# A change to a kernel

A Trainium2 kernel in Tile. Each change is traced through the code before it is run; then its result is given, and at the end why.

## The reference

~~~python
import math
import jax, jax.numpy as jnp
from jax import lax
import numpy as np
D_MODEL = 1024
BATCH = 1
SEQ = 512
DEPTH = 1
D_MIX = D_MODEL
HEAD_DIM = 64
SB_HEADS = 8
SB_WIDTH = SB_HEADS * HEAD_DIM
SG_HEADS = 8
SG_WIDTH = SG_HEADS * HEAD_DIM
D_IN = 3 * SB_WIDTH + 2 * SG_WIDTH
CHUNK = 128
Q_BLOCK = 128
N_GROUPS = 4
EXPERTS_PER_GROUP = 8
TOP_K = 2
D_EXPERT = 512
EPS = 1e-6
kernel_name = "hymba_style_stickbreak_sgmlp_hiermoe"
def rmsnorm(x, g):
    xf = x.astype(jnp.float32)
    y = xf * lax.rsqrt(jnp.mean(xf * xf, axis=-1, keepdims=True) + EPS)
    return (y * g.astype(jnp.float32)).astype(x.dtype)
def stick_breaking_attention(q, k, v):
    B, S, H, Dh = q.shape
    nb = S // Q_BLOCK
    scale = 1.0 / math.sqrt(Dh)
    k = k.transpose(0, 2, 1, 3)
    v = v.transpose(0, 2, 1, 3)
    q_blocks = q.transpose(0, 2, 1, 3).reshape(B, H, nb, Q_BLOCK, Dh).transpose(2, 0, 1, 3, 4)
    key_pos = jnp.arange(S)
    def one_block(args):
        qb, blk = args
        z = jnp.einsum('bhqd,bhkd->bhqk', qb, k).astype(jnp.float32) * scale
        q_pos = blk * Q_BLOCK + jnp.arange(Q_BLOCK)
        mask = key_pos[None, :] < q_pos[:, None]
        log_beta = jax.nn.log_sigmoid(z)
        log_1m_beta = jnp.where(mask, jax.nn.log_sigmoid(-z), 0.0)
        after = lax.cumsum(log_1m_beta, axis=log_1m_beta.ndim - 1, reverse=True) - log_1m_beta
        a = jnp.where(mask, jnp.exp(log_beta + after), 0.0)
        return jnp.einsum('bhqk,bhkd->bhqd', a.astype(v.dtype), v)
    out = lax.map(one_block, (q_blocks, jnp.arange(nb)))
    return out.transpose(1, 0, 3, 2, 4).reshape(B, S, H * Dh)
def chunked_spatial_gating(u, vg, sg_norm_g, w_spatial, b_spatial):
    B, S, _ = u.shape
    nc = S // CHUNK
    u = jax.nn.gelu(u)
    vg = rmsnorm(jax.nn.gelu(vg), sg_norm_g)
    vg = vg.reshape(B, nc, CHUNK, SG_HEADS, HEAD_DIM)
    causal = jnp.tril(jnp.ones((CHUNK, CHUNK), dtype=w_spatial.dtype))
    w_masked = w_spatial * causal[None]
    mixed = jnp.einsum('hts,bcshd->bcthd', w_masked, vg) + b_spatial.T[None, None, :, :, None]
    return u * mixed.reshape(B, S, SG_WIDTH)
def hierarchical_moe(x, w_router_group, b_router_group, w_router_expert, b_router_expert,
                     w_gate, w_up, w_down):
    B, S, D = x.shape
    xt = x.reshape(-1, D)
    n = xt.shape[0]
    g_logits = (xt @ w_router_group).astype(jnp.float32) + b_router_group.astype(jnp.float32)
    g_probs = jax.nn.softmax(g_logits, axis=-1)
    g_idx = jnp.argmax(g_logits, axis=-1)
    g_onehot = jax.nn.one_hot(g_idx, N_GROUPS, dtype=jnp.float32)
    g_weight = jnp.sum(g_probs * g_onehot, axis=-1)
    e_logits_all = jnp.einsum('nd,gde->nge', xt, w_router_expert).astype(jnp.float32) \
        + b_router_expert.astype(jnp.float32)[None]
    e_logits = jnp.sum(e_logits_all * g_onehot[:, :, None], axis=1)
    e_probs = jax.nn.softmax(e_logits, axis=-1)
    top_p, top_i = lax.top_k(e_probs, TOP_K)
    top_p = top_p / jnp.sum(top_p, axis=-1, keepdims=True)
    e_w = jnp.sum(jax.nn.one_hot(top_i, EXPERTS_PER_GROUP, dtype=jnp.float32) * top_p[..., None], axis=1)
    combine = (g_onehot[:, :, None] * (g_weight[:, None] * e_w)[:, None, :]).astype(x.dtype)
    out = jnp.zeros((n, D), dtype=x.dtype)
    for g in range(N_GROUPS):
        h = jax.nn.silu(jnp.einsum('nd,edf->nef', xt, w_gate[g])) * jnp.einsum('nd,edf->nef', xt, w_up[g])
        out = out + jnp.einsum('nef,efd->nd', h * combine[:, g, :, None], w_down[g])
    return out.reshape(B, S, D)
def setup_inputs(seed: int = 0) -> dict:
    key = jax.random.key(seed)
    ks = jax.random.split(key, 20)
    f32 = jnp.float32
    nrm = lambda k, shape, s: jax.random.normal(k, shape, f32) * s
    gain = lambda k, shape: 1.0 + 0.02 * jax.random.normal(k, shape, f32)
    L, G, E = DEPTH, N_GROUPS, EXPERTS_PER_GROUP
    return {
        "x": jax.random.normal(ks[0], (BATCH, SEQ, D_MODEL), f32),
        "attn_norm_g": gain(ks[1], (L, D_MODEL)),
        "w_in": nrm(ks[2], (L, D_MODEL, D_IN), D_MODEL ** -0.5),
        "sg_norm_g": gain(ks[3], (L, SG_WIDTH)),
        "w_spatial": nrm(ks[4], (L, SG_HEADS, CHUNK, CHUNK), CHUNK ** -0.5),
        "b_spatial": gain(ks[5], (L, SG_HEADS, CHUNK)),
        "sb_out_norm_g": gain(ks[6], (L, SB_WIDTH)),
        "sg_out_norm_g": gain(ks[7], (L, SG_WIDTH)),
        "w_out": nrm(ks[8], (L, D_MIX, D_MODEL), D_MIX ** -0.5),
        "ffn_norm_g": gain(ks[9], (L, D_MODEL)),
        "w_router_group": nrm(ks[10], (L, D_MODEL, G), D_MODEL ** -0.5),
        "b_router_group": nrm(ks[11], (L, G), 0.01),
        "w_router_expert": nrm(ks[12], (L, G, D_MODEL, E), D_MODEL ** -0.5),
        "b_router_expert": nrm(ks[13], (L, G, E), 0.01),
        "w_gate": nrm(ks[14], (L, G, E, D_MODEL, D_EXPERT), D_MODEL ** -0.5),
        "w_up": nrm(ks[15], (L, G, E, D_MODEL, D_EXPERT), D_MODEL ** -0.5),
        "w_down": nrm(ks[16], (L, G, E, D_EXPERT, D_MODEL), D_EXPERT ** -0.5),
        "final_norm_g": gain(ks[17], (D_MODEL,)),
    }
def reference(x, attn_norm_g, w_in, sg_norm_g, w_spatial, b_spatial, sb_out_norm_g, sg_out_norm_g,
              w_out, ffn_norm_g, w_router_group, b_router_group, w_router_expert, b_router_expert,
              w_gate, w_up, w_down, final_norm_g):
    B, S, _ = x.shape
    h = x
    for layer in range(DEPTH):
        hn = rmsnorm(h, attn_norm_g[layer])
        proj = hn @ w_in[layer]
        q, k, v, u, vg = jnp.split(proj, [SB_WIDTH, 2 * SB_WIDTH, 3 * SB_WIDTH, 3 * SB_WIDTH + SG_WIDTH], axis=-1)
        shp = (B, S, SB_HEADS, HEAD_DIM)
        sb_out = stick_breaking_attention(q.reshape(shp), k.reshape(shp), v.reshape(shp))
        sg_out = chunked_spatial_gating(u, vg, sg_norm_g[layer], w_spatial[layer], b_spatial[layer])
        mixed = jnp.concatenate([rmsnorm(sb_out, sb_out_norm_g[layer]),
                                 rmsnorm(sg_out, sg_out_norm_g[layer])], axis=-1)
        h = h + mixed @ w_out[layer]
        hn = rmsnorm(h, ffn_norm_g[layer])
        h = h + hierarchical_moe(hn, w_router_group[layer], b_router_group[layer],
                                 w_router_expert[layer], b_router_expert[layer],
                                 w_gate[layer], w_up[layer], w_down[layer])
    return rmsnorm(h, final_norm_g)
_drawn_inputs = setup_inputs
def setup_inputs(seed=0):
    import zlib
    import numpy as np
    out = dict(_drawn_inputs(seed))
    spreads = {}
    factors = {'sg_norm_g': 5.018,
     'b_spatial': 3.899,
     'sb_out_norm_g': 3.166,
     'sg_out_norm_g': 4.167,
     'ffn_norm_g': 3.012,
     'b_router_group': 4.4,
     'b_router_expert': 4.963,
     'final_norm_g': 2.876}
    for name, (base, spread) in spreads.items():
        noise = np.random.default_rng([zlib.crc32(name.encode()), seed]).standard_normal(out[name].shape)
        drawn = base * np.exp(spread * noise) if base else spread * noise
        out[name] = __import__('jax').numpy.asarray(drawn.astype(out[name].dtype))
    for name, factor in factors.items():
        out[name] = (out[name] * factor).astype(out[name].dtype)
    return out
~~~

## The kernel

This version passes the check below. Parts that the changes do not touch are left out, as marked.

~~~python
from contextlib import ExitStack
import concourse.bass as bass
import concourse.tile as tile
from concourse import mybir
from concourse.masks import make_identity
from concourse._compat import with_exitstack
F32 = mybir.dt.float32
F32R = mybir.dt.float32r
BF = mybir.dt.bfloat16
I32 = mybir.dt.int32
AF = mybir.ActivationFunctionType
OP = mybir.AluOpType
AX = mybir.AxisListType
ET = mybir.EngineType
PS = bass.MemoryType.PSUM
DR = bass.MemoryType.DRAM
P = 128
T = 512
NCH = 4
D = 1024
KD = 8
NH = 8
E = 32
F = 512
EPS = 1e-6
BIG = 1.0e30
SLOTS = 96
SL0 = 48
SL2 = 64
SL1 = SLOTS - SL0
R0 = SLOTS - SL2
PAD = 4096.0
NRB = 2
NRC = 0
NSB = 8
# ... lines 36 to 42 stand in the diff
                 w_gate, w_up, w_down, fing, out, dbg=None):
    nc = tc.nc
    dma = nc.sync.dma_start
    def bcast(ap2d, cols):
# ... lines 47 to 53 stand in the diff
    xn_d = dram.tile([T, D], F32, name="xn_d")
# ... lines 55 to 65 stand in the diff
        if pool:
            nc.gpsimd.tensor_tensor(lo, src, hi.bitcast(F32), op=OP.subtract)
        else:
            nc.vector.tensor_tensor(lo, src, hi.bitcast(F32), op=OP.subtract)
        return hi, lo
    def mm3(ps, l, r, first, last):
        (lh, ll), (rh, rl) = l, r
        nc.tensor.matmul(ps, lh, rh, start=first, stop=False)
        nc.tensor.matmul(ps, lh, rl, start=False, stop=False)
        nc.tensor.matmul(ps, ll, rh, start=False, stop=last)
    fea_s, feb_s, xtp = ExitStack(), ExitStack(), ExitStack()
    fea = fea_s.enter_context(tc.tile_pool(name="fea", bufs=1))
    feb = feb_s.enter_context(tc.tile_pool(name="feb", bufs=1))
    xt = xtp.enter_context(tc.tile_pool(name="xtp", bufs=1, side="right")).tile([P, KD, T], F32, name="xt")
    gTs = per.tile([P, KD], F32, name="gTs")
# ... lines 81 to 112 left out
    nc.vector.scalar_tensor_tensor(sec, sec, 1.0, identf, op0=OP.mult, op1=OP.mult, accum_out=second)
# ... lines 114 to 122 left out
    def rsqrt(dst, ms, n, add=EPS):
        nc.vector.tensor_scalar(ms, ms, add, None, op0=OP.add)
        nc.gpsimd.tensor_tensor(dst, ms, mhalf[:, :n], op=OP.pow)
    xhi = fea.tile([P, KD, T], F32R, tag="mh", name="xhi")
    xlo = fea.tile([P, KD, T], F32R, tag="ml", name="xlo")
    def split_T(t_, i):
        return split_piece(wqk[t_][:, i], f"w{t_}_{i}")
    wq0 = split_T(0, 0)
    for k in range(KD):
        nc.scalar.activation(xhi[:, k], xt[:, k], AF.Copy, scale=gTs[:, k:k + 1])
        nc.vector.scalar_tensor_tensor(xlo[:, k], xt[:, k], gTs[:, k:k + 1], xhi[:, k].bitcast(F32),
                                       op0=OP.mult, op1=OP.subtract)
# ... lines 135 to 137 left out
    ucum = feb.tile([P, P], F32R, name="ucum")
    nc.vector.tensor_scalar(ucum, jp, 0.0, -1.0, op0=OP.is_le, op1=OP.mult)
    mones = feb.tile([P, P], F32R, name="mones")
    nc.vector.tensor_scalar(mones, jp, 0.0, -1.0, op0=OP.mult, op1=OP.add)
    cmask = feb.tile([P, P], BF, name="cmask")
    nc.vector.tensor_scalar(cmask, jp, 0.0, -BIG, op0=OP.is_le, op1=OP.mult)
    sggs = per.tile([P, NCH], F32, name="sggs")
    sbgs = per.tile([P, NCH], F32, name="sbgs")
    sogs = per.tile([P, NCH], F32, name="sogs")
    for t_, s_ in ((sggs, sgg), (sbgs, sbg), (sogs, sog)):
        dma(t_, s_)
    ms1 = per.tile([P, NCH], F32, name="ms1")
    rs1 = per.tile([P, NCH], F32, name="rs1")
    vgn = feb.tile([P, NCH, 512], F32, name="vgn")
    uT = feb.tile([P, NCH, T], F32, name="uT")
# ... lines 153 to 162 stand in the diff
        if ps is None:
            ps = mp.tile([P, T], F32, tag="mm", name=f"pT{t_}_{i}")
        for k in range(KD):
            mm3(ps, (w[:, k], wl[:, k]), (xhi[:, k], xlo[:, k]), k == 0, k == KD - 1)
        return ps
    def proj_R(i, evac):
        pieces = [split_piece(wrow[i][:, 2 * j:2 * j + 2], f"w{i}_{j}") for j in range(4)]
        for c in range(NCH):
            ps = mp.tile([P, 512], F32, tag="mm", name=f"pR{i}_{c}")
            ts_ = slice(c * P, (c + 1) * P)
            for k in range(KD):
                hi, lo = pieces[k // 2]
                mm3(ps, (xhi[:, k, ts_], xlo[:, k, ts_]), (hi[:, k % 2], lo[:, k % 2]), k == 0, k == KD - 1)
            evac(c, ps)
    OFF = {0: 0, 1: 512, 3: 896, 2: 1024}
    ZW = 1280
    st, QK = {}, {}
    def evac_qk(hp, nm, ps, scale):
        t = ap_.tile([P, T], F32, tag=nm, name=f"{nm}{hp}")
        nc.vector.scalar_tensor_tensor(t, ps, scale, rsB, op0=OP.mult, op1=OP.mult)
        hi = ap_.tile([P, T], F32R, tag=nm + "h", name=f"{nm}h{hp}")
        lo = ap_.tile([P, T], F32R, tag=nm + "l", name=f"{nm}l{hp}")
        nc.scalar.copy(hi, t)
        nc.vector.tensor_tensor(lo, t, hi.bitcast(F32), op=OP.subtract)
        QK[hp, nm] = (hi, lo)
# ... lines 188 to 191 left out
    def proj_qk0():
        zq = zp.tile([P, 3, T], F32, tag="z", name="zq")
        proj_T(0, 0, wq0, zq[:, 0])
        proj_T(0, 1, wk0, zq[:, 1])
        for c in range(NCH):
            if c % 2 == 0:
                nc.scalar.activation(vgn[:, 2:4].rearrange("p a b -> p (a b)"), h[:, c], AF.Square, scale=1.0 / 32.0, accum_out=ms1[:, c:c + 1])
            else:
                nc.vector.scalar_tensor_tensor(vgn[:, 0:2].rearrange("p a b -> p (a b)"), h[:, c], 1.0 / 1024.0,
                                               h[:, c], op0=OP.mult, op1=OP.mult, accum_out=ms1[:, c:c + 1])
# ... lines 202 to 207 left out
    def att_qk(hd):
        hp, r0 = hd // 2, (hd % 2) * 64
        z = zp.tile([P, 1536], F32, tag="z", name=f"z{hd}")
        (qh, ql), (kh, kl) = QK[hp, "q"], QK[hp, "k"]
        rs_ = slice(r0, r0 + 64)
        for c in range(NCH):
            zc = z[:, OFF[c]:OFF[c] + T - c * P]
            ks = slice(c * P, (c + 1) * P)
            for n, (kk, qq) in enumerate(((kh, qh), (kh, ql), (kl, qh))):
                nc.tensor.matmul(zc, kk[rs_, ks], qq[rs_, c * P:], start=n == 0 and c != 3, stop=False,
# ... lines 218 to 220 left out
        hi = ap_.tile([P, ZW], F32R, tag="shi", bufs=2, name=f"shi{hd}")
        lo = ap_.tile([P, ZW], F32R, tag="slo", name=f"slo{hd}")
# ... lines 223 to 226 left out
        nc.vector.scalar_tensor_tensor(t, zz, 0.0, t, op0=OP.max, op1=OP.add)
        nc.vector.tensor_copy(hi, t)
        nc.vector.tensor_tensor(lo, t, hi.bitcast(F32), op=OP.subtract)
        st[hd] = (z, t, hi, lo)
    def att_cum(hd):
        z, t, hi, lo = st[hd]
        for c in range(NCH):
            o = OFF[c]
            for cc in range(c, NCH):
# ... lines 236 to 238 left out
                nc.tensor.matmul(dst, lhs, hi[:, oo:oo + ww], start=False, stop=False, skip_group_check=True)
                nc.tensor.matmul(dst, lhs, lo[:, oo:oo + ww], start=False, stop=cc == NCH - 1,
                                 skip_group_check=True)
        nc.scalar.activation(t, z[:, :ZW], AF.Exp)
    def att_av(hp):
# ... lines 244 to 250 left out
        for r in range(2):
            nc.vector.tensor_copy(sbT[r * 64:r * 64 + 64, hp], st[2 * hp + r][0][r * 64:r * 64 + 64, :512])
    sqs, rsb = {}, {}
    def branch_sq(b, src, hp):
        if hp == 0:
            sqs[b] = feb.tile([P, T], F32, name=f"sq{b}")
            nc.scalar.activation(sqs[b], src[:, hp], AF.Square)
        else:
            t = feb.tile([P, T], F32, tag="sqt", bufs=2, name=f"sqt{b}_{hp}")
            nc.scalar.activation(t, src[:, hp], AF.Square)
            nc.gpsimd.tensor_tensor(sqs[b], sqs[b], t, op=OP.add)
    def branch_split(b, src, g, hp):
        nc.scalar.activation(mh[:, b * 4 + hp], src[:, hp], AF.Copy, scale=g[:, hp:hp + 1])
        nc.vector.scalar_tensor_tensor(ml[:, b * 4 + hp], src[:, hp], g[:, hp:hp + 1],
                                       mh[:, b * 4 + hp].bitcast(F32), op0=OP.mult, op1=OP.subtract)
    def branch_scale(b):
        pm = mp.tile([P, T], F32, tag="mm", name=f"pm{b}")
        for c in range(NCH):
            nc.tensor.matmul(pm[:, c:c + 1], sqs[b][:, c * P:(c + 1) * P], meanc, start=True, stop=True,
                             skip_group_check=True)
        msb = per.tile([P, NCH], F32, name=f"msb{b}")
        nc.vector.tensor_copy(msb, pm[:, :NCH])
        rsb[b] = per.tile([P, NCH], F32, name=f"rb{b}")
        rsqrt(rsb[b], msb, NCH)
    meanc = per.tile([P, 1], F32, name="meanc")
    nc.vector.memset(meanc, 1.0 / 512.0)
    wst = feb.tile([P, NH, P], F32, name="wst")
    bB = feb.tile([P, NCH, P], F32, name="bB")
    proj_qk0()
    proj_R(0, lambda c, ps: nc.scalar.activation(vr[:, c], ps, AF.Copy, scale=rs1[:, c:c + 1]))
    for hp in range(NCH):
        att_qk(2 * hp)
        att_qk(2 * hp + 1)
        att_cum(2 * hp)
        att_cum(2 * hp + 1)
        att_av(hp)
        branch_sq(0, sbT, hp)
        if hp < 3:
            if hp == 1:
                wqk[1] = raw_tile("wqk1").rearrange("p (b k c) -> p b k c", b=4, k=KD)
                for i in range(4):
# ... lines 292 to 297 stand in the diff
    load_wR(1)
    wqk[2] = raw_tile("wqk2").rearrange("p (b k c) -> p b k c", b=4, k=KD)
    for i in range(4):
        load_wT(2, i)
    tril = feb.tile([P, P], F32, name="tril")
    nc.gpsimd.tensor_scalar(tril, jp, 0.0, None, op0=OP.is_ge)
    dma(wst, wsT)
    nc.gpsimd.tensor_tensor(wst, wst, tril[:, None, :].to_broadcast([P, NH, P]), op=OP.mult)
    for r in range(2):
        dma(bB[r * 64:(r + 1) * 64], bass.AP(tensor=bsp.tensor, offset=bsp.offset + r * P,
                                             ap=[[0, 64], [2 * P, NCH], [1, P]]))
    W = {}
    nraw = [0]
    def load_w(e, i):
        t_ = raw_tile(f"r{e}_{i}", rings[nraw[0] % len(rings)])
        nraw[0] += 1
        dma(t_, (w_gate, w_up, w_down)[i][e])
        W.setdefault(e, [None] * 3)[i] = t_
    order = [(0, 0), (0, 1)] + [x for e in range(1, E) for x in ((e, 0), (e - 1, 2), (e, 1))] + [(E - 1, 2)]
    nload = [0]
    def load_next(n=1):
        for x in order[nload[0]:nload[0] + n]:
            load_w(*x)
        nload[0] += n
    rings = [ringb] * NRB + [ringa] * 2
    load_next(NRB)
    msv = per.tile([P, NCH], F32, name="msv")
    rsv = per.tile([P, NCH], F32, name="rsv")
    def ev_vg(c, ps):
        nc.scalar.activation(vgn[:, c], ps, AF.Gelu_apprx_tanh, scale=rs1[:, c:c + 1])
        sq_ = feb.tile([P, T], F32, tag="sqt", bufs=2, name=f"sqv{c}")
        nc.scalar.activation(sq_, vgn[:, c], AF.Square, scale=512.0 ** -0.5, accum_out=msv[:, c:c + 1])
        rsqrt(rsv[:, c:c + 1], msv[:, c:c + 1], 1)
        nc.vector.tensor_scalar(vgn[:, c], vgn[:, c], rsv[:, c:c + 1], None, op0=OP.mult)
    proj_R(1, ev_vg)
    for hp in range(NCH):
        nc.vector.tensor_tensor(uT[:, hp], proj_T(2, hp), rsB, op=OP.mult)
        nc.scalar.activation(uT[:, hp], uT[:, hp], AF.Gelu_apprx_tanh)
    nc.scalar.preload_act_table_set("natural_log_exp_and_others")
    wo = [None, None]
    for b in (0, 1):
        wo[b] = raw_tile(f"wo{b}").rearrange("p (k c) -> p k c", k=NCH)
        for n in range(2):
# ... lines 341 to 350 stand in the diff
                hd = 2 * hp + r
                nc.tensor.matmul(mx[r * 64:(r + 1) * 64, c * P:(c + 1) * P], vgn[:, c, hd * 64:(hd + 1) * 64],
                                 wst[:, hd], start=True, stop=True, skip_group_check=True)
        tmp = feb.tile([P, T], F32, tag="sqt", bufs=2, name=f"tm{hp}")
        nc.vector.scalar_tensor_tensor(tmp.rearrange("p (c t) -> p c t", c=NCH), mx.rearrange("p (c t) -> p c t", c=NCH),
# ... lines 356 to 374 stand in the diff
    ffgs = rw.tile([P, KD], F32, name="ffgs")
    dma(ffgs, ffg)
    brB = rw.tile([P, 36], F32, name="brB")
    dma(brB, bcast(br, 36))
    ffB = rw.tile([P, KD, P], F32, name="ffB")
    dma(ffB, bcast(ffp, D))
    for k in range(KD):
        nc.vector.tensor_scalar(wrs[:, k], wrs[:, k], ffgs[:, k:k + 1], None, op0=OP.mult)
    trib = rw.tile([P, P], BF, name="trib")
    nc.gpsimd.tensor_scalar(trib, slotf, tlocf, None, op0=OP.is_gt)
    onesb = rw.tile([P, P], BF, name="onesb")
    nc.gpsimd.memset(onesb, 1.0)
    def labels(pool, name, *runs, n=P, tag="lab", bufs=1):
        t_ = pool.tile([P, n], F32, tag=tag, bufs=bufs, name=name)
        nc.gpsimd.memset(t_, -1.0)
        o = 0
        for v, w, *m in runs:
            m = m[0] if m else 1
            nc.gpsimd.iota(t_[:, o:o + w * m], pattern=[[1, w], [0, m]], base=v, channel_multiplier=0,
                           allow_small_or_imprecise_dtypes=True)
            o += w * m
        return t_
    lab1 = labels(rw, "lab1", (SL2, R0), (SL0, SL2 - SL0), n=SL1)
# ... lines 398 to 404 stand in the diff
    G4 = L[:, :, :4]
    gm = rw.tile([P, NCH], F32, name="gm")
    m1 = rw.tile([P, NCH], F32, name="m1")
    m2 = rw.tile([P, NCH], F32, name="m2")
    oab = keep.tile([P, 2, NCH, 32], BF, name="oab")
    code = rw.tile([P, 2, NCH, 2, 32], BF, name="code")
    soh = rw.tile([P, 2, NCH, SL0], BF, name="soh")
    pos = keep.tile([P, 2, NCH], F32, name="pos")
    hT, xn = {}, {}
    def rt(name, *shape, dt=F32):
# ... lines 415 to 428 stand in the diff
                             scale=1.0 / 32.0, accum_out=msh[:, n, c:c + 1])
        if n == 0:
            nc.vector.tensor_scalar(msh[:, 0, c:c + 1], msh[:, 0, c:c + 1], EPS, None, op0=OP.add)
        else:
            rsqrt(rs2[:, c:c + 1], msh[:, 1, c:c + 1], 1, msh[:, 0, c:c + 1])
    def with_gain(c, n, eng):
        if n == 0:
            xn[c] = rw.tile([P, KD, P], F32, tag="xn", bufs=2, name=f"xn{c}")
        ps_ = slice(n * 64, (n + 1) * 64)
        eng.tensor_tensor(xn[c][:, :, ps_], h[:, c, n * 512:(n + 1) * 512].rearrange("t (p k) -> t k p", k=KD),
                          ffB[:, :, ps_], op=OP.mult)
    def store_xn(c):
        nc.scalar.activation(xn[c], xn[c], AF.Copy, scale=rs2[:, c:c + 1])
        dma(xn_d[c * P:(c + 1) * P], xn[c])
    def turn(c, n):
        pt = tp.tile([P, 512], F32, tag="pt", name=f"pt{c}_{n}")
# ... lines 445 to 447 left out
        hT[c, n] = rw.tile([P, 4, P], F32, tag="hT", bufs=2, name=f"hT{c}_{n}")
# ... lines 449 to 453 left out
    def first_max(name, val, mx, n):
        sc = rw.tile([P, n], F32, tag=f"sc{n}", bufs=2, name=name + "_s")
        m = rw.tile([P, 1], F32, tag="fm", bufs=4, name=name + "_m")
        nc.vector.scalar_tensor_tensor(sc, val, mx, desc[:, :n], op0=OP.is_equal, op1=OP.mult)
# ... lines 458 to 461 left out
    def route(c):
        c1 = slice(c, c + 1)
        nc.vector.scalar_tensor_tensor(L[:, c], lg[:, c], rs2[:, c1], brB, op0=OP.mult, op1=OP.add)
# ... lines 465 to 469 left out
        nc.vector.tensor_scalar(pen, sc, m, -BIG, op0=OP.not_equal, op1=OP.mult)
        yield
        em = rw.tile([P, 32], F32, tag="em", bufs=2, name=f"em{c}")
        nc.vector.tensor_tensor(em.rearrange("p (g e) -> p g e", g=4),
                                L[:, c, 4:].rearrange("p (g e) -> p g e", g=4),
                                pen[:, :, None].to_broadcast([P, 4, 8]), op=OP.add)
        yield
        for w, mx in enumerate((m1, m2)):
# ... lines 478 to 482 left out
            if w == 0:
                nc.vector.scalar_tensor_tensor(em, oab[:, 0, c], -3.0 * BIG, em, op0=OP.mult, op1=OP.add)
                yield
        nc.gpsimd.tensor_scalar(code[:, :, c, 0], oab[:, :, c], tlocf, None, op0=OP.mult)
        nc.gpsimd.tensor_scalar(code[:, :, c, 1], oab[:, :, c], float(c - 32), None, op0=OP.mult)
    def go(n, *gens):
        for _ in range(n):
            for g in gens:
                next(g, None)
    def pos_mm(c):
        ms = [(trib if cc == c else onesb, oab[:, w, cc]) for cc in range(c + 1) for w in range(2)]
        for i, (l_, r_) in enumerate(ms):
            nc.tensor.matmul(pos_ps[:, c * 32:(c + 1) * 32], l_, r_, start=i == 0, stop=i == len(ms) - 1,
                             skip_group_check=True)
    def positions(c):
        for w in range(2):
            jk = rw.tile([P, 32], F32, tag="jk", bufs=2, name=f"jk{c}_{w}")
            nc.vector.scalar_tensor_tensor(jk, pos_ps[:, c * 32:(c + 1) * 32], 1.0, oab[:, w, c], op0=OP.mult,
                                           op1=OP.mult, accum_out=pos[:, w, c:c + 1])
        nc.vector.tensor_tensor(soh[:, :, c], slotf[:, None, :SL0].to_broadcast([P, 2, SL0]),
                                pos[:, :, c:c + 1].to_broadcast([P, 2, SL0]), op=OP.is_equal)
    def onehot(oh, lab, n, sh):
        nc.vector.tensor_tensor(oh[:, :, :n], lab[:, None, :n].to_broadcast([P, 8, n]),
                                sh.rearrange("p w c -> p (w c)")[:, :, None].to_broadcast([P, 8, n]), op=OP.is_equal)
    def shifted(base, pool, name):
        sh = pool.tile([P, 2, NCH], F32, tag="ssh", bufs=1, name=f"ssh{name}")
        nc.vector.tensor_scalar(sh, pos, float(-base), None, op0=OP.add)
        return sh
    def rows_mm(ps, oh, cs, n):
        for c in cs:
            for w in range(2):
                nc.tensor.matmul(ps[:n], oh[:, w, c], code[:, w, c].rearrange("p a e -> p (a e)"),
                                 start=w == 0 and c == 0, stop=w == 1 and c == NCH - 1, skip_group_check=True)
    def rows(ps, name, n):
        tl = rw.tile([P, 32], F32, tag="stl", bufs=1, name=f"stl{name}")
        nc.vector.tensor_scalar(tl[:n], ps[:n, :32], PAD, None, op0=OP.add)
# ... lines 519 to 549 stand in the diff
        pc, pn = divmod(u - 1, 2)
# ... lines 551 to 565 stand in the diff
        if u > 0:
# ... lines 567 to 584 stand in the diff
        for w in range(2):
            nc.tensor.matmul(pos_ps[:, 128:160], onesb, oab[:, w, c], start=c == 0 and w == 0,
# ... lines 587 to 593 stand in the diff
        gi = GI[part]
        nc.gpsimd.indirect_dma_start(out=xg[o:o + n], out_offset=None, in_=xn_d,
                                     in_offset=bass.IndirectOffsetOnAxis(ap=gi[:n, e:e + 1], axis=0),
                                     bounds_check=T - 1, oob_is_err=False)
    counts = {}
    def count(e, en):
        if (e, en) not in counts:
            counts[e, en] = nc.values_load(cnt[:1, e:e + 1], engines=[en], min_val=0, max_val=T)
        return counts[e, en]
    def over(e):
# ... lines 604 to 611 stand in the diff
    onehot(soh.rearrange("p w c s -> p (w c) s"), lab1, SL1, pos)
    rows_mm(gb, soh, range(NCH), SL1)
    GI.append(rows(gb, "b", SL1))
    over(0)
    gd = rt("gd", NCH, 4)
    nc.vector.tensor_tensor(gd, G4, gm[:, :, None].to_broadcast([P, NCH, 4]), op=OP.subtract)
    ge = rt("ge", NCH, 4)
    nc.scalar.activation(ge, gd, AF.Exp)
    gs = rt("gs", NCH)
    tred(gs, ge, OP.add)
    dd = rt("dd", NCH)
    nc.vector.tensor_tensor(dd, m2, m1, op=OP.subtract)
    rr = rt("rr", NCH)
    nc.scalar.activation(rr, dd, AF.Exp)
    cw = keep.tile([P, 2, NCH], F32, name="cw")
    den = rt("den", NCH)
    nc.vector.scalar_tensor_tensor(den, rr, 1.0, gs, op0=OP.add, op1=OP.mult)
    nc.vector.reciprocal(cw[:, 0], den)
    nc.vector.tensor_tensor(cw[:, 1], cw[:, 0], rr, op=OP.mult)
    cmx = rt("cmx", 1)
    tred(cmx, pos_ps[:, 128:160], OP.max)
    nc.vector.tensor_copy(cnt[:, 32:33], cmx)
    two = keep.tile([P, 32], F32, name="two")
    nc.vector.tensor_scalar(two, pos_ps[:, 128:160], float(SL2), None, op0=OP.is_le)
# ... lines 636 to 641 stand in the diff
    tokf = mo.tile([P, T], mybir.dt.int16, name="tokf")
    nc.gpsimd.iota(tokf, pattern=[[1, T]], base=0, channel_multiplier=0)
    cf = mo.tile([P, 8, 2, 32], F32, name="cf")
    for w in range(2):
        for i, v in enumerate((tokc, cw[:, w])):
            nc.vector.tensor_tensor(cf[:, w * NCH:(w + 1) * NCH, i], oab[:, w],
                                    v[:, :, None].to_broadcast([P, NCH, 32]), op=OP.mult)
    def slot_tables(ps, oh):
        for i in range(8):
            nc.tensor.matmul(ps, oh[:, i], cf[:, i].rearrange("p a e -> p (a e)"), start=i == 0, stop=i == 7)
    psg = ctx.enter_context(tc.tile_pool(name="psg", bufs=2, space=PS))
    psm = ctx.enter_context(tc.tile_pool(name="psm", bufs=6, space=PS))
    def bank(name, *shape):
        return psm.tile([P, *shape], F32, tag="m", name=name)
    def parts(xs, x):
# ... lines 657 to 660 left out
    for t_ in (*xs2, hs1):
        nc.vector.tensor_scalar(t_[:, :, SLOTS:].rearrange("p k s a -> p k (s a)"),
                                identf[:, None, :2 * R0].to_broadcast([P, t_.shape[1], 2 * R0]), 0.0, None,
                                op0=OP.mult)
    def prep(e):
        xs = xs2[e % 2]
        for n in range(2):
            px = bank(f"px{e}_{n}", 4, SLOTS)
# ... lines 669 to 671 left out
            ks = slice(4 * n, 4 * n + 4)
            parts(xs[:, ks], px)
        XS[e] = xs
        SEL[e] = mo.tile([P, SLOTS], F32, tag="sel", bufs=2, name=f"sel{e}")
        nc.vector.tensor_scalar(SEL[e], slotf[:, :SLOTS], rsel[:, e:e + 1], None, op0=OP.is_equal)
    def product(e, blocks, first, last):
        mm = nc.tensor.matmul
        with tc.If(count(e, ET.PE) > SL2) as cmp:
            for (x, hi, lo, ps), f_, l_ in zip(blocks, first, last):
                mm(ps, x[:, :, 0], hi, start=f_, stop=False, skip_group_check=True)
                mm(ps, x[:, :, 0], lo, start=False, stop=False, skip_group_check=True)
                mm(ps, x[:, :, 1], hi, start=False, stop=l_, skip_group_check=True)
        with cmp.Else():
            for (x, hi, lo, ps), f_, l_ in zip(blocks, first, last):
                xa = x[:, R0:SLOTS].rearrange("p s a -> p (s a)")
                mm(ps, xa, hi, start=f_, stop=False, skip_group_check=True)
                mm(ps, xa, lo, start=False, stop=l_, skip_group_check=True)
    def gate_up(e, i):
        ps = GU[e, i] = psg.tile([P, F], F32, tag="gu", name=f"gu{e}_{i}")
        product(e, [(XS[e][:, k], PC[e, i, k // 2][0][:, k % 2], PC[e, i, k // 2][1][:, k % 2], ps)
                    for k in range(KD)], [k == 0 for k in range(KD)], [k == KD - 1 for k in range(KD)])
    def evac(e, i):
        SG[e, i] = mo.tile([P, 4, P], F32, tag="sg", name=f"sg{e}_{i}")
        (nc.scalar.copy, nc.vector.tensor_copy)[EV[i]](SG[e, i], GU[e, i].rearrange("s (p j) -> s j p", j=4))
    def turned(e, i):
        ft = bank(f"ft{e}_{i}", 4, SLOTS)
        for j in range(4):
            nc.tensor.matmul(ft[:, j], SG[e, i][:, j], SEL[e], start=True, stop=True, skip_group_check=True)
        return ft
    def act_gate(e):
        g = mo.tile([P, 4, SLOTS], F32, tag="g", name=f"g{e}")
        nc.scalar.activation(g, turned(e, 0), AF.Silu)
        SG[e] = g
    def act_up(e):
        t_ = SG[e]
        nc.vector.tensor_tensor(t_, turned(e, 1), SG[e], op=OP.mult)
        parts(hs1, t_)
    def down(e):
        YS[e] = [bank(f"y{e}_{n}", 512) for n in range(2)]
        b = [(j, n) for j in range(4) for n in range(2)]
        product(e, [(hs1[:, j], PC[e, 2, j][0][:, n], PC[e, 2, j][1][:, n], YS[e][n]) for j, n in b],
                [j == 0 for j, _ in b], [j == 3 for j, _ in b])
    def results(e):
        yh = mo.tile([P, D], F32R, tag="yh", bufs=NYB, name=f"yh{e}")
        yl = mo.tile([P, D], F32R, tag="yl", bufs=NYB, name=f"yl{e}")
        for n in range(2):
            cs = slice(n * 512, (n + 1) * 512)
            nc.scalar.activation(yh[:, cs], YS[e][n], AF.Copy, scale=tab[:, 1, e:e + 1])
            nc.vector.scalar_tensor_tensor(yl[:, cs], YS[e][n], tab[:, 1, e:e + 1], yh[:, cs].bitcast(F32),
                                           op0=OP.mult, op1=OP.subtract)
        YS[e] = (yh, yl)
# ... lines 723 to 726 left out
    def add_rows(ps, e, u, first, last):
        (yh, yl), oh = YS[e], OHT[e]
        c, n = divmod(u, 2)
# ... lines 730 to 732 left out
    def into_h(ps, u):
        c, n = divmod(u, 2)
        cs = slice(n * 512, (n + 1) * 512)
        nc.vector.tensor_tensor(h[:, c, cs], ps, h[:, c, cs], op=OP.add)
    def combine(es, *units):
        for u in units:
            ps = bank(f"cb{es[0]}_{u}", 512)
# ... lines 740 to 743 left out
    def tables():
# ... lines 745 to 752 left out
        nc.vector.tensor_tensor(tabd, tabd, two[:, None, :].to_broadcast([P, 2, 32]), op=OP.mult)
        nc.vector.tensor_tensor(tab, tab, tabd, op=OP.add)
        nc.vector.tensor_scalar(tab[:, 0], tab[:, 0], PAD, None, op0=OP.add)
    def big(e, nm, gi, tf):
        wg, wu, wd = W[e]
        xg2 = split.tile([P, D], F32, tag="hi", name=f"xg2{nm}")
# ... lines 759 to 762 left out
        x2 = split.tile([P, KD, P], F32, tag="hi", name=f"x2{nm}")
        for n in range(2):
            px = bank(f"p2{nm}_{n}", 4, P)
# ... lines 766 to 770 left out
        for i, w in enumerate((wg, wu)):
            wk = w.rearrange("p (k f) -> p k f", k=KD)
            ps = psg.tile([P, F], F32, tag="gu", name=f"g2{nm}_{i}")
            for k in range(KD):
                nc.tensor.matmul(ps, x2[:, k], wk[:, k], start=k == 0, stop=k == KD - 1)
            pg.append(ps)
        g2 = mo.tile([P, 4, P], F32, tag="sg", name=f"gg{nm}")
        nc.scalar.activation(g2, pg[0].rearrange("s (p j) -> s j p", j=4), AF.Silu)
        nc.vector.tensor_tensor(g2, pg[1].rearrange("s (p j) -> s j p", j=4), g2, op=OP.mult)
        ft = bank(f"f2{nm}", 4, P)
        for j in range(4):
            nc.tensor.transpose(ft[:, j], g2[:, j], identf)
        h2 = mo.tile([P, 4, P], F32, tag="g", name=f"h2{nm}")
        nc.vector.tensor_copy(h2, ft)
        wdk = wd.rearrange("p (j c) -> p j c", j=4)
        y2 = split.tile([P, D], F32, tag="hi", name=f"y2{nm}")
        for n in range(2):
            ps = bank(f"yy{nm}_{n}", 512)
            for j in range(4):
                nc.tensor.matmul(ps, h2[:, j], wdk[:, j, n * 512:(n + 1) * 512], start=j == 0, stop=j == 3)
            nc.scalar.activation(y2[:, n * 512:(n + 1) * 512], ps, AF.Copy, scale=tf[:, 1, e:e + 1])
        oh = split.tile([P, T], F32, tag="hi", name=f"o2{nm}")
        nc.vector.tensor_scalar(oh, tokf, tf[:, 0, e:e + 1], None, op0=OP.is_equal)
        for c in range(NCH):
            for n in range(2):
                cs = slice(n * 512, (n + 1) * 512)
# ... lines 797 to 803 stand in the diff
        due = ((e - 3, e - 2), range(4)) if e % 2 else ((e - 4, e - 3), range(4, 8))
        es, units = due if e > 2 else ((), ())
        if e > 0:
            evac(e - 1, 1)
            if e < E:
                split_w(e, 0, 2, 3)
                load_next()
        if e < E:
            gate_up(e, 0)
        if e > 0:
            split_w(e - 1, 2, 0, 1)
        if e < E:
            evac(e, 0)
        if e == 0:
            tables()
            gate_up(e, 1)
        if e > 0:
            act_up(e - 1)
            split_w(e - 1, 2, 2, 3)
            load_next()
# ... lines 824 to 834 left out
        if 0 < e < E:
            split_w(e, 1, 0, 1)
# ... lines 837 to 840 left out
        if 0 < e < E:
            split_w(e, 1, 2, 3)
            load_next()
# ... lines 844 to 847 left out
        if e + 1 < E:
            split_w(e + 1, 0, 0, 1)
    manual.close()
    EN = [ET.PE, ET.Activation, ET.DVE, ET.Pool, ET.SP]
    n_max = nc.values_load(cnt[:1, 32:33], engines=EN, min_val=0, max_val=T)
    with tc.If(n_max > SLOTS):
# ... lines 854 to 856 left out
        for j in range(4):
            oh2 = split.tile([P, 8, P], F32, tag="hi", name=f"oh2{j}")
# ... lines 859 to 863 left out
            nc.vector.tensor_scalar(tf[:, 0], tf[:, 0], PAD, None, op0=OP.add)
            nc.vector.tensor_copy(gi, tf[:, 0])
            tabs.append((gi, tf))
        for e in range(E):
            n_e = nc.values_load(cnt[:1, e:e + 1], engines=EN, min_val=0, max_val=T)
            with tc.If(n_e > SLOTS):
# ... lines 870 to 872 left out
                for j in range(1, 4):
                    with tc.If(n_e > SLOTS + j * P):
                        big(e, f"{e}_{j}", *tabs[j])
    finB = split.tile([P, D], F32, tag="hi", name="finB")
    dma(finB, bcast(fing, D))
    last = []
    for u in range(8):
        last.append(bank(f"cl{u}", 512) if u < 6 else psg.tile([P, F], F32, tag="gu", name=f"cl{u}"))
# ... lines 881 to 886 left out
    for c in range(NCH):
        o = split.tile([P, D], F32, tag="hi", name=f"o{c}")
        for n in range(2):
            cs = slice(n * 512, (n + 1) * 512)
            nc.scalar.activation(o[:, cs], h[:, c, cs], AF.Square, scale=1.0 / 32.0, accum_out=ms3[:, c, n:n + 1])
        nc.vector.tensor_scalar(ms3[:, c, :1], ms3[:, c, :1], ms3[:, c, 1:], EPS, op0=OP.add, op1=OP.add)
        nc.gpsimd.tensor_tensor(rs3[:, c:c + 1], ms3[:, c, :1], mhalf[:, :1], op=OP.pow)
        nc.vector.scalar_tensor_tensor(o, h[:, c], rs3[:, c:c + 1], finB, op0=OP.mult,
                                                           op1=OP.mult)
# ... lines 896 to 941 left out
~~~

## The check

Each version is built for the chip and then run in the instruction-level simulator with its race detector on. The run must end, and the outputs must be finite and agree with the reference within bounds. A version can fail by a data race, a semaphore race, a deadlock, NaN or inf, wrong values, a read of memory that it has not written, or a refusal by the build. The simulator fills memory that was never written with NaN and refuses most reads of bytes that still belong to an earlier tile. Tile gives a tile its slot at its first write; tiles of one tag take their slots in the order in which the code first writes them, while other ready work may be reordered; a deadlock over slots is found when the kernel is built.

## Change 1, to the kernel above

~~~diff
--- before.py
+++ after.py
@@ -36,7 +36,7 @@
 NYB = 3
 CB = 1
 EV = (0, 1)
-SPL = (0, 1, 2, 4, 6, 6, 7, 8, 8, 8, 9, 10, 10, 10, 10, 10, 10, 10)
+SPL = (0, 0, 1, 1, 2, 3, 4, 5, 5, 6, 7, 8, 9, 9, 9, 9, 9, 9)
 POOLP = ((0, 2), (0, 2), (0,))
 @with_exitstack
 def layer_kernel(ctx, tc, xr, xT, gT, w_inT, w_inR, sgg, wsT, bsp, sbg, sog, w_out, ffp, ffg, wr, br,
@@ -47,7 +47,7 @@
         return bass.AP(tensor=ap2d.tensor, offset=ap2d.offset, ap=[[0, P], [1, cols]])
     per = ctx.enter_context(tc.tile_pool(name="per", bufs=1))
     split = ctx.enter_context(tc.tile_pool(name="split", bufs=NSB))
-    splits, nsplit = [split] * NSB, [0]
+    splits = [split] * NSB
     ringa = ctx.enter_context(tc.tile_pool(name="ringa", bufs=2))
     dram = ctx.enter_context(tc.tile_pool(name="dram", bufs=1, space=DR))
     h = per.tile([P, NCH, D], F32, name="h")
@@ -55,11 +55,11 @@
     def raw_tile(name, pool=None):
         return (pool or ringa).tile([P, 4096], F32, tag="raw", name=name)
     def next_split():
-        nsplit[0] += 1
-        return splits[nsplit[0] % len(splits)]
+        splits.append(splits.pop(0))
+        return splits[-1]
     def more_splits(n, name):
         pool = ctx.enter_context(tc.tile_pool(name=name, bufs=n, side="right"))
-        splits.extend([pool] * n)
+        splits[:0] = [pool] * n
     def split_piece(src, name, pool=False):
         hi, lo = (next_split().tile(list(src.shape), F32R, tag="hi", name=f"{i}_{name}") for i in ("hi", "lo"))
         nc.scalar.copy(hi, src)
@@ -153,10 +153,10 @@
     sbT = feb.tile([P, NCH, T], F32, name="sbT")
     rsB = feb.tile([P, T], F32, name="rsB")
     xtp.close()
-    att, attp = ExitStack(), ExitStack()
+    att, attp, zps = ExitStack(), ExitStack(), ExitStack()
     ap_ = att.enter_context(tc.tile_pool(name="ap", bufs=1, side="right"))
-    zp = attp.enter_context(tc.tile_pool(name="zp", bufs=2, space=PS))
     mp = attp.enter_context(tc.tile_pool(name="mp", bufs=2, space=PS))
+    zp = zps.enter_context(tc.tile_pool(name="zp", bufs=2, space=PS))
     vr = ap_.tile([P, NCH, 512], F32, name="vr")
     def proj_T(t_, i, w=None, ps=None):
         w, wl = w or split_T(t_, i)
@@ -292,6 +292,7 @@
                     load_wT(1, i)
             proj_qk(hp + 1)
     att.close()
+    zps.close()
     ringb = ctx.enter_context(tc.tile_pool(name="ringb", bufs=NRB, side="right"))
     more_splits(4, "split2")
     keep = ctx.enter_context(tc.tile_pool(name="keep", bufs=1, side="right"))
@@ -341,10 +342,23 @@
             dma(wo[b][:, :, n * 512:(n + 1) * 512], w_out[b][:, :, n * 512:(n + 1) * 512])
     mh = fea.tile([P, KD, T], F32R, tag="mh", name="mhi")
     ml = fea.tile([P, KD, T], F32R, tag="ml", name="mlo")
-    for hp in range(NCH):
-        branch_split(0, sbT, sbgs, hp)
-    branch_scale(0)
-    for hp in range(NCH):
+    wp = ExitStack()
+    op_ = wp.enter_context(tc.tile_pool(name="op", bufs=3, space=PS))
+    tp = wp.enter_context(tc.tile_pool(name="tp", bufs=1, space=PS))
+    rp = wp.enter_context(tc.tile_pool(name="rp", bufs=1, space=PS))
+    PW = {}
+    def split_wo(b, n, i):
+        src = wo[b][:, 2 * i:2 * i + 2, n * 512:(n + 1) * 512]
+        PW.setdefault((b, n), []).append(split_piece(src, f"o{b}_{n}_{i}"))
+    def wo_mm(ps, b, n, c, *ks):
+        ts_ = slice(c * P, (c + 1) * P)
+        for k in ks:
+            hi, lo = PW[b, n][k // 2]
+            mm3(ps, (mh[:, b * 4 + k, ts_], ml[:, b * 4 + k, ts_]), (hi[:, k % 2], lo[:, k % 2]), k == 0, k == 3)
+    def wo_add(ps, b, n, c):
+        cs = slice(n * 512, (n + 1) * 512)
+        nc.vector.scalar_tensor_tensor(h[:, c, cs], ps, rsb[b][:, c:c + 1], h[:, c, cs], op0=OP.mult, op1=OP.add)
+    def mix(hp):
         mx = mp.tile([P, T], F32, tag="mm", name=f"mx{hp}")
         for c in range(NCH):
             for r in range(2):
@@ -356,19 +370,49 @@
                                        sggs[:, hp:hp + 1], bB[:, hp, None, :].to_broadcast([P, NCH, P]),
                                        op0=OP.mult, op1=OP.add)
         nc.vector.tensor_tensor(uT[:, hp], uT[:, hp], tmp, op=OP.mult)
-        branch_sq(1, uT, hp)
-        branch_split(1, uT, sogs, hp)
-    branch_scale(1)
-    attp.close()
+    XS, PC, GU, HS, YS, SG, SEL = {}, {}, {}, {}, {}, {}, {}
+    def split_w(e, i, *pcs):
+        for pc in pcs:
+            src = W[e][i][:, pc * 1024:(pc + 1) * 1024].rearrange("p (a c) -> p a c", a=2)
+            PC[e, i, pc] = split_piece(src, f"e{e}_{i}_{pc}", pc in POOLP[i])
+    early_splits = [(split_wo, 0, 1, 1), (split_wo, 1, 0, 0), (split_wo, 1, 0, 1), (split_wo, 1, 1, 0),
+                    (split_wo, 1, 1, 1)]
+    early_splits += [(split_w, 0, 0, pc) for pc in range(4)]
+    def ahead(u):
+        for f_ in early_splits[SPL[u]:SPL[u + 1]]:
+            f_[0](*f_[1:])
+            if f_ in ((split_wo, 0, 1, 1), (split_wo, 1, 1, 1), (split_w, 0, 0, 3)):
+                load_next()
+    for n, i in ((0, 0), (0, 1), (1, 0)):
+        split_wo(0, n, i)
+    manual = ExitStack()
+    manual.enter_context(tc.manual_schedule())
+    branch_scale(0)
+    branch_split(0, sbT, sbgs, 0)
+    branch_split(0, sbT, sbgs, 1)
+    mix(0)
+    branch_split(0, sbT, sbgs, 2)
+    mix(1)
+    branch_split(0, sbT, sbgs, 3)
+    for u in range(8):
+        n, c = divmod(u, 4)
+        ps = op_.tile([P, 512], F32, tag="o", name=f"o0_{n}_{c}")
+        wo_mm(ps, 0, n, c, *range(4))
+        if u < 2:
+            mix(u + 2)
+        if u < 4:
+            branch_sq(1, uT, u)
+            branch_split(1, uT, sogs, u)
+        if u == 5:
+            branch_scale(1)
+        wo_add(ps, 0, n, c)
+        ahead(u)
     feb_s.close()
     more_splits(4, "split3")
     early = ctx.enter_context(tc.tile_pool(name="early", bufs=1, side="right"))
     xg = early.tile([SLOTS, D], F32, name="xg")
     nc.gpsimd.memset(xg, 0.0)
-    wp, rws = ExitStack(), ExitStack()
-    op_ = wp.enter_context(tc.tile_pool(name="op", bufs=3, space=PS))
-    tp = wp.enter_context(tc.tile_pool(name="tp", bufs=2, space=PS))
-    rp = wp.enter_context(tc.tile_pool(name="rp", bufs=1, space=PS))
+    rws = ExitStack()
     rw = rws.enter_context(tc.tile_pool(name="rw", bufs=1))
     wrs = rw.tile([P, KD, 36], F32, name="wrs")
     dma(wrs, wr)
@@ -398,7 +442,8 @@
     lab2 = ("lab2", (SL0, SL2 - SL0, 2), (0, SL0, 2))
     lab3 = ("lab3", (SL2, R0), (SL0, SL2 - SL0), (0, SL0))
     lg = rp.tile([P, NCH, 36], F32, name="lg")
-    pos_ps = rp.tile([P, 160], F32, name="pos_ps")
+    ps_ = rp.tile([P, 224], F32, name="pos_ps")
+    pos_ps, sps = ps_[:, :160], ps_[:, 160:]
     msh = rw.tile([P, 2, NCH], F32, name="msh")
     rs2 = per.tile([P, NCH], F32, name="rs2")
     L = rw.tile([P, NCH, 36], F32, name="L")
@@ -415,14 +460,6 @@
         return rw.tile([P, *shape], dt, name=name)
     def tred(o, i, op):
         nc.vector.tensor_reduce(o, i, axis=AX.X, op=op)
-    def wo_mm(ps, b, n, c, *ks):
-        ts_ = slice(c * P, (c + 1) * P)
-        for k in ks:
-            hi, lo = PW[b, n][k // 2]
-            mm3(ps, (mh[:, b * 4 + k, ts_], ml[:, b * 4 + k, ts_]), (hi[:, k % 2], lo[:, k % 2]), k == 0, k == 3)
-    def wo_add(ps, b, n, c):
-        cs = slice(n * 512, (n + 1) * 512)
-        nc.vector.scalar_tensor_tensor(h[:, c, cs], ps, rsb[b][:, c:c + 1], h[:, c, cs], op0=OP.mult, op1=OP.add)
     def square(c, n):
         sq_ = rw.tile([P, 512], BF, tag="sq", bufs=1, name=f"rsq{c}_{n}")
         nc.scalar.activation(sq_, h[:, c, n * 512:(n + 1) * 512], AF.Square,
@@ -519,31 +556,6 @@
         gi = keep.tile([P, 32], I32, name=f"gi{name}")
         nc.vector.scalar_tensor_tensor(gi[:n], ps[:n, 32:], 128.0, tl[:n], op0=OP.mult, op1=OP.add)
         return gi
-    XS, PC, GU, HS, YS, SG, SEL = {}, {}, {}, {}, {}, {}, {}
-    def split_w(e, i, *pcs):
-        for pc in pcs:
-            src = W[e][i][:, pc * 1024:(pc + 1) * 1024].rearrange("p (a c) -> p a c", a=2)
-            PC[e, i, pc] = split_piece(src, f"e{e}_{i}_{pc}", pc in POOLP[i])
-    PW = {}
-    def split_wo(b, n, i):
-        src = wo[b][:, 2 * i:2 * i + 2, n * 512:(n + 1) * 512]
-        PW.setdefault((b, n), []).append(split_piece(src, f"o{b}_{n}_{i}"))
-    manual = ExitStack()
-    manual.enter_context(tc.manual_schedule())
-    early_splits = [(split_wo, b, n, i) for b, n, i in ((0, 1, 0), (0, 1, 1), (1, 0, 0), (1, 0, 1), (1, 1, 0), (1, 1, 1))]
-    early_splits += [(split_w, 0, 0, pc) for pc in range(4)]
-    split_wo(0, 0, 0)
-    split_wo(0, 0, 1)
-    for u in range(8):
-        n, c = divmod(u, 4)
-        ps = op_.tile([P, 512], F32, tag="o", name=f"o0_{n}_{c}")
-        wo_mm(ps, 0, n, c, *range(4))
-        for f_ in early_splits[SPL[u]:SPL[u + 1]]:
-            f_[0](*f_[1:])
-            if f_ == (split_wo, 0, 1, 1) or f_ == (split_wo, 1, 1, 1):
-                load_next()
-        wo_add(ps, 0, n, c)
-    sps = tp.tile([P, 64], F32, tag="sps", bufs=1, name="spsa")
     R = [route(c) for c in range(NCH)]
     for u in range(9):
         c, n = divmod(u, 2)
@@ -551,15 +563,16 @@
         if u < 8:
             ps = op_.tile([P, 512], F32, tag="o", name=f"o1_{n}_{c}")
             wo_mm(ps, 1, n, c, 0, 1)
+        if 3 <= u < 8:
+            go(14 if u == 7 else 8, R[(u - 3) // 2])
         if u > 0:
             square(pc, pn)
             turn(pc, pn)
             with_gain(pc, pn, nc.vector if u == 8 else nc.gpsimd)
         if u in (5, 7):
             pos_mm((u - 5) // 2)
-            positions((u - 5) // 2)
-        if 3 <= u < 8:
-            go(8, R[(u - 3) // 2])
+        if u == 5:
+            positions(0)
         if u < 8:
             wo_mm(ps, 1, n, c, 2, 3)
             wo_add(ps, 1, n, c)
@@ -567,18 +580,15 @@
             logits(pc, pn)
         if u in (3, 5, 7):
             store_xn((u - 3) // 2)
-        if u in (6, 8):
-            rows_mm(sps, soh, ((u - 6) // 2,), SL0)
-        for f_ in early_splits[SPL[u + 8]:SPL[u + 9]]:
-            f_[0](*f_[1:])
-            if f_ == (split_w, 0, 0, 3):
-                load_next()
+        if u == 6:
+            rows_mm(sps, soh, (0,), SL0)
+        ahead(u + 8)
     go(8, R[2])
     store_xn(3)
     pos_mm(2)
-    go(4, R[3])
+    positions(1)
     positions(2)
-    rows_mm(sps, soh, (2,), SL0)
+    rows_mm(sps, soh, (1, 2), SL0)
     go(16, R[3])
     pos_mm(3)
     for c in range(NCH):
@@ -587,7 +597,6 @@
                              stop=c == NCH - 1 and w == 1, skip_group_check=True)
     positions(3)
     rows_mm(sps, soh, (3,), SL0)
-    split_w(0, 1, 0)
     GI = [rows(sps, "a", SL0)]
     def gather(e, part):
         n, o = ((SL0, SL1), (SL1, 0))[part]
@@ -604,8 +613,7 @@
         with tc.If(count(e, ET.Pool) > SL0):
             gather(e, 1)
     gather(0, 0)
-    split_w(0, 1, 1, 2, 3)
-    load_next()
+    split_w(0, 1, 0, 1)
     cnt = keep.tile([P, 33], I32, name="cnt")
     nc.vector.tensor_copy(cnt[:, :32], pos_ps[:, 128:160])
     gb = tp.tile([P, 64], F32, tag="pt", name="spsb")
@@ -636,6 +644,7 @@
     rsel = keep.tile([P, 32], F32, name="rsel")
     nc.vector.tensor_scalar(rsel, two, second, tlocf, op0=OP.mult, op1=OP.add)
     wp.close()
+    attp.close()
     rws.close()
     fea_s.close()
     mo = ctx.enter_context(tc.tile_pool(name="mo", bufs=1))
@@ -797,7 +806,10 @@
                 ps = bank(f"c2{nm}_{c}_{n}", 512)
                 nc.tensor.matmul(ps, oh[:, c * P:(c + 1) * P], y2[:, cs], start=True, stop=True)
                 nc.vector.tensor_tensor(h[:, c, cs], ps, h[:, c, cs], op=OP.add)
+    split_w(0, 1, 2)
     prep(0)
+    split_w(0, 1, 3)
+    load_next()
     gather(1, 0)
     over(1)
     for e in range(E + 1):
~~~

### Trace

1. The diff, hunk by hunk.
- `SPL` is retimed.
- `splits` becomes a rotating list, and `more_splits` now prepends.
- `zp` moves to its own stack, opened after `mp`, and is closed right after `att`.
- `op`, `tp` (bufs 2 to 1) and `rp` open earlier, while `mp` stays open.
- `branch_*`, `mix` and the `split_wo` calls interleave with the first w_out loop under `manual_schedule`.
- The separate PSUM tile `sps` disappears. It becomes columns 160:224 of the `pos_ps` tile, now `[P, 224]`.
- The second loop reorders `go`, `positions` and `rows_mm`; `split_w(0, 1, ...)` and one `load_next` move later; `attp.close()` follows `wp.close()`.

2. PSUM banks. In attention, `mp` holds 2 and `zp` holds 2 x 3 = 6, so 8. After `zps.close()`: `mp` 2, `op` 3, `tp` 1 (tag "pt"), `rp` 2 (`lg`, and the 224 x 4 = 896-byte tile in one bank). The sum is 8. The stack order also holds: `zp` was opened last and is closed before `op` opens; `wp` closes before `attp`. `psg` 2 plus `psm` 6 open afterwards. Space closes.

3. Split slots. Question: can a manual order wait on a slot whose reader comes later? Before `split3` there are 12 slots, or 6 pieces. Three pieces precede the loop: (0,0,0), (0,0,1), (0,1,0). `ahead(1)` takes `early_splits[0:1]`, `ahead(3)` [1:2], `ahead(4)` [2:3], which makes six. `ahead(5)` reuses the slots of (0,0,0), last read by `wo_mm` at u = 3 (n = 0), and `ahead(6)` those of (0,0,1), also last read at u = 3. Then `splits[:0] = [pool] * n` puts the four `split3` slots at the front, so `ahead(8)` and `ahead(9)` use them. `ahead(10)` and `ahead(11)` take the slots of (0,1,0) and (0,1,1), last read at u = 7 of the first loop. `split_w(0, 1, 0, 1)` reuses (1,0,*), last read in the second loop, which has ended. Pieces 2 and 3 reuse (1,1,*), likewise done. Every reuse follows the last reader in program order.

4. Raw ring. `load_next()` after (0,1,1) needs a `ringa` slot. By then (0,0,0), (0,0,1), (0,1,0) and (0,1,1) have read all of `wo[0]`. The one after (1,1,1) follows all reads of `wo[1]`. Closed.

5. Operands of the first loop. Block u = 0 reads `mh[:, 0..3]` and `ml[:, 0..3]`, written by `branch_split(0, sbT, sbgs, 0..3)` before the loop. `mix(0)` and `mix(1)` precede it and `mix(2)`, `mix(3)` come at u = 0 and 1; `branch_sq(1, uT, u)` at u = 2 therefore reads a mixed `uT[:, 2]`. `branch_scale(1)` at u = 5 follows the four `branch_sq(1, ...)` calls. `rsb[1]` is first read in the second loop. `feb_s.close()` comes after the loop, so `sqt` tiles and `vgn` live long enough.

6. Routing order. At u = 3, `go(8, R[0])` needs the logits of chunk 0, whose second half is made at u = 2 (u - 1 = 1, pc = 0, pn = 1). At u = 5 R[1] needs u = 4, and at u = 7 R[2] needs u = 6. `pos_mm(1)` at u = 7 follows 16 steps of R[1], from u = 5 and 6. Part of `route` is left out, so its exact yield count is not formed; the printed order gives the writers first.

7. The shared bank. `rows_mm` is unchanged: `start=w == 0 and c == 0, stop=w == 1 and c == NCH - 1`. So one `sps` accumulation stays open from c = 0 to c = 3. `pos_mm` starts a new group each call: `start=i == 0`. Both now write the same tile, hence the same bank. Question: does a start on columns 0:160 disturb columns 160:224? The Trainium skill's PSUM page states that a first matmul clears the written bits of the whole 2 KiB bank over every quadrant it writes, whichever columns it addresses, and a later matmul without that flag overwrites where the bit is clear. The kernel itself depends on this: `att_qk` uses `start=n == 0 and c != 3`, since chunk 3 at column 896 shares the bank of chunk 1 at 512.

8. Running the PE order by hand:
- u = 5: `pos_mm(0)` starts.
- u = 6: `rows_mm(sps, soh, (0,))` starts, clears the bank and sets bits in `sps` on quadrants 0 and 1 (48 rows). The finished `pos` data survives.
- u = 7: `pos_mm(1)` starts with 128 output partitions. All bits in the bank clear, those of `sps` included.
- After the loop: `pos_mm(2)` starts and clears again. `rows_mm(sps, soh, (1, 2), SL0)` has start False; c = 1, w = 0 meets clear bits and overwrites the chunk 0 sum. The following three matmuls add.
- `pos_mm(3)` starts, and the totals matmul on `pos_ps[:, 128:160]` has `start=c == 0 and w == 0`. Both clear the bits.
- `rows_mm(sps, soh, (3,), SL0)`: w = 0 overwrites chunks 1 and 2, w = 1 adds.
At the end `sps` holds chunk 3 only. Semaphores cannot change this, because TensorE writes in issue order and Tile adds waits, not flags. `skip_group_check=True` silences the group check here.

9. Consequence. `rows(sps, "a", SL0)` computes 4096 + token + 128(c - 32). A slot whose token lies in chunk 0, 1 or 2 now reads zeros, giving 4096 + 0 = 4096. In `gather`, `bounds_check=T - 1, oob_is_err=False` skips such a row, so `xg` keeps the memset zeros or an earlier expert's row. `counts`, `two` and `tab` come from other matmuls, so those slots are still combined into their tokens. About three quarters of the tokens in the first 48 slots of each expert get a wrong expert input. All values stay finite: 48 rows of `sps` are written, and `xg` was cleared.

10. Forecast. Banks, slots, ring loads and operand order close. The lost partial sums in the merged `pos_ps`/`sps` bank are certain on every schedule, since the flags and PE order are fixed. No printed line produces NaN or an unwritten read. The run should end with finite outputs far from the reference.

Verdict before the run: it gives wrong values (chance of passing: 4 in 100).

### Result

The version gave wrong values.

~~~text
output 0 (1, 512, 1024): relative error 7.377e-01 (under 2e-2 is asked for); farthest at (0, 300, 175): 9.60012435913086 for -5.459951877593994
~~~

## Trying a fix

Steps 7 to 9 of the trace found it: relative error 7.377e-01, with 9.60012435913086 in place of -5.459951877593994, fits the `sps` sums lost to later starts in the shared `pos_ps` bank. One start, in `pos_mm(0)`, must serve every group there.

~~~diff
--- before.py
+++ after.py
@@ -530,5 +530,5 @@
         ms = [(trib if cc == c else onesb, oab[:, w, cc]) for cc in range(c + 1) for w in range(2)]
         for i, (l_, r_) in enumerate(ms):
-            nc.tensor.matmul(pos_ps[:, c * 32:(c + 1) * 32], l_, r_, start=i == 0, stop=i == len(ms) - 1,
+            nc.tensor.matmul(pos_ps[:, c * 32:(c + 1) * 32], l_, r_, start=c == 0 and i == 0, stop=i == len(ms) - 1,
                              skip_group_check=True)
     def positions(c):
@@ -550,5 +550,6 @@
             for w in range(2):
                 nc.tensor.matmul(ps[:n], oh[:, w, c], code[:, w, c].rearrange("p a e -> p (a e)"),
-                                 start=w == 0 and c == 0, stop=w == 1 and c == NCH - 1, skip_group_check=True)
+                                 start=w == 0 and c == 0 and ps is not sps, stop=w == 1 and c == NCH - 1,
+                                 skip_group_check=True)
     def rows(ps, name, n):
         tl = rw.tile([P, 32], F32, tag="stl", bufs=1, name=f"stl{name}")
@@ -594,5 +595,5 @@
     for c in range(NCH):
         for w in range(2):
-            nc.tensor.matmul(pos_ps[:, 128:160], onesb, oab[:, w, c], start=c == 0 and w == 0,
+            nc.tensor.matmul(pos_ps[:, 128:160], onesb, oab[:, w, c], start=False,
                              stop=c == NCH - 1 and w == 1, skip_group_check=True)
     positions(3)
~~~

`pos_mm(0)` writes 128 partitions first and clears the whole bank. The other position groups, the totals and `sps` use disjoint columns, so each first matmul meets clear bits, overwrites, and later ones add. `gb` is another tile and keeps its start. Bank count and order stay the same. The risk is a second numerical fault masked by this one, or an objection to groups without their own start, though `att_qk` already has one. Chance of passing: 90 in 100.

The patched version passed the check.

The run confirms that the retimed kernel with the merged `pos_ps`/`sps` bank passes; the patched version was not run on a chip. The patch cures the fault, adds no order and keeps the shared tile. What it gives up is local freedom: the bank now depends on `pos_mm(0)` being issued first there, over all 128 partitions. The three edited flags were tested together. The try says that one start must serve every group, which is stricter than the rule: the start of `rows_mm(sps, soh, (0,), SL0)` came after the chunk 0 position group had ended and before any other group had begun, so it cleared no bit that was still needed. The faults were the later starts, in `pos_mm(1)` to `pos_mm(3)` and in the totals. No other printed tile shows the same slip.

## Why change 1 failed

The rule that decides the case is from the Trainium skill's PSUM page: a start clears written bits over the whole bank on each quadrant it writes, and a matmul without start overwrites where the bit is clear. Before the change `sps` had its own slot, `tag="sps"` in `tp`, and so a bank that no `pos_mm` start reached. By the same page a chip would lose these sums too, without an error.

The trace in hindsight. The forecast before the change was run was right. Steps 7 and 8 decided the case, and the failing token, 300, fits, since chunk 2 covers 256 to 383. Recounted: 2 + 6 banks, then 2 + 3 + 1 + 2, 896 bytes, 12 split slots as six pieces, and the `SPL` ranges. The build accepted both versions and both runs ended, which settles the space and deadlock doubts of steps 2 to 4. The pass of the patched version, with the loop order unchanged, bears out steps 5 and 6, though the yield count of `route` rests on left-out lines, as does step 9's word on `tab`.

To carry over. When a PSUM tile is merged into another's bank, list every start flag issued there while any accumulation is still open, since disjoint columns do not protect a sum that resumes after another group's start.
